# A change to a kernel

A Trainium2 kernel in raw Bass. Each change is traced through the code before it is run; then its result is given, and at the end why.

## The inputs

From the reference program:

~~~python
D_MODEL = 1024
BATCH = 1
SEQ = 256
DEPTH = 1
HEAD_DIM = 64
RET_W = 3 * D_MODEL // 8
RET_HEADS = RET_W // HEAD_DIM
HGRN_W = 3 * D_MODEL // 8
HGRN_HEADS = HGRN_W // HEAD_DIM
HGRN_DK = HEAD_DIM
GLA_W = D_MODEL // 4
GLA_HEADS = GLA_W // HEAD_DIM
GLA_DK = HEAD_DIM // 2
GLA_QK = GLA_HEADS * GLA_DK
GLA_GATE_RANK = 16
GLA_TAU = 16.0
D_MIX = RET_W + HGRN_W + GLA_W
CHUNK = 64
ROPE_BASE = 10000.0
EPS = 1e-6
F_MIN = 1e-30
N_GROUPS = 4
EXPERTS_PER_GROUP = 8
N_EXPERTS = N_GROUPS * EXPERTS_PER_GROUP
TOP_K_INNER = 2
D_EXPERT = D_MODEL // 4
N_MOD = 6
IN_PROJ_SIZES = (RET_W,) * 4 + (HGRN_W,) * 4 + (GLA_QK, GLA_QK, GLA_W, GLA_W, GLA_GATE_RANK)
IN_PROJ_DIM = sum(IN_PROJ_SIZES)
DEPTH_2 = 2
SSM_EXPAND = 2
SSM_D_INNER = SSM_EXPAND * D_MODEL
SSM_HEAD_DIM = 64
SSM_HEADS = SSM_D_INNER // SSM_HEAD_DIM
SSM_GROUPS = 4
SSM_STATE = 128
SSM_CONV = 4
SSM_CHUNK = 128
SSM_CONV_DIM = SSM_D_INNER + 2 * SSM_GROUPS * SSM_STATE
ATT_HEAD_DIM = 64
REL_BUCKETS = 32
def setup_inputs(seed=0):
    out = dict(first_inputs(seed))
    for name, value in second_inputs(seed + 1).items():
        if name != "x":
            out[name + "_2"] = value
    return out
def setup_inputs(seed=0):
    import zlib
    import numpy as np
    out = dict(_drawn_inputs(seed))
    spreads = {}
    factors = {'norm_mix': 4.782,
     'norm_ffn': 4.519,
     'ret_norm': 6.799,
     'hgrn_norm': 8.0,
     'gla_wa2': 3.099,
     'gla_ba': 6.058,
     'gla_norm': 8.0,
     'router_group_b': 8.0,
     'router_expert_b': 6.1,
     'norm_mix_g_2': 2.903,
     'norm_ffn_g_2': 3.069,
     'hy_conv_b_2': 8.0,
     'hy_d_skip_2': 32.8,
     'hy_ssm_norm_g_2': 4.72,
     'rel_table_2': 8.0,
     'cv_b_pw1_2': 8.0,
     'cv_b_dw_2': 8.0,
     'cv_ln_g_2': 5.306,
     'cv_ln_b_2': 31.939,
     'cv_b_pw2_2': 23.661}
    for name, (base, spread) in spreads.items():
        noise = np.random.default_rng([zlib.crc32(name.encode()), seed]).standard_normal(out[name].shape)
        drawn = base * np.exp(spread * noise) if base else spread * noise
        out[name] = jnp.asarray(drawn.astype(out[name].dtype))
    for name, factor in factors.items():
        out[name] = (out[name] * factor).astype(out[name].dtype)
    return out
~~~

## The kernel

This version passes the check below. Parts that the changes do not touch are left out, as marked.

~~~python
from contextlib import ExitStack
import concourse.bass as bass
from concourse import mybir
F32 = mybir.dt.float32
I32 = mybir.dt.int32
ALU = mybir.AluOpType
ACT = mybir.ActivationFunctionType
AX = mybir.AxisListType
ds = bass.ds
P = 128
D = 1024
S = 256
TT = S // P
KT = D // P
# ... lines 15 to 22 stand in the diff
RET_H, HGRN_H, GLA_H, GLA_DK = 6, 6, 4, 32
# ... lines 24 to 26 left out
GROUPS, PER_GROUP, EXPERTS, SLOTS = 4, 8, 32, 32
LEVELS = 8
SSM_IN, SSM_H, SSM_G, STATE, CONV = 2048, 32, 4, 128, 4
# ... lines 30 to 32 left out
TAPS = 31
# ... lines 34 to 37 left out
        self.sem, self.n = sem, 0
# ... lines 39 to 42 left out
def _program(nc, t, out, top):
    serial = [0]
    phase_sems = []
    def lasting_sem(name):
        return top.enter_context(nc.semaphore(name))
    def pool_dma_sem(name):
        serial[0] += 1
        return top.enter_context(nc.semaphore(f"{name}_{serial[0]}"))
    def sem(name):
        serial[0] += 1
        scope = ExitStack()
        s = scope.enter_context(nc.semaphore(f"{name}_{serial[0]}"))
        phase_sems.append((scope, s))
        return s
# ... lines 57 to 64 left out
        for scope, _ in reversed(old):
            scope.close()
    def sb(scope, name, shape, dt=F32, side=None):
        serial[0] += 1
        return scope.enter_context(nc.sbuf_tensor(f"{name}_{serial[0]}", shape, dt, side=side))
    def bc(ap, axis, n):
        v = ap.unsqueeze(axis)
        shape = list(v.shape)
        shape[axis] = n
        return v.broadcast_to(shape)
    ring = sb(top, "ring", [P, RING, 8 * CW])
    X = sb(top, "X", [P, TT, D])
    HT = sb(top, "HT", [P, KT, S])
    ident = sb(top, "ident", [P, P])
# ... lines 79 to 85 left out
    PS = top.enter_context(nc.psum_tensor("PS", [P, 8, 512], F32))
# ... lines 87 to 91 left out
        def step(ins):
            marks.n += 1
            ins.then_inc(marks.sem, 1)
            eng.wait_ge(marks.sem, marks.n)
# ... lines 96 to 121 left out
    QUAD = 4
    QUADS = EXPERTS // QUAD
# ... lines 124 to 154 left out
    segment("pw1", [pk(t["cv_w_pw1"][0], h * D + c * CW) for c in range(4) for h in range(2)])
# ... lines 156 to 162 stand in the diff
            place = j % EARLY
            return place if place >= RING else (segs["moe"].base + place) % RING
        return n % RING
    slots, before, turns, last_in = [], [], [], {}
    for n in range(len(stream)):
        slots.append(slot_of(n))
        before.append(last_in.get(slots[n]))
# ... lines 170 to 177 stand in the diff
            sp.wait_ge(used, before[n] + 1)
        shape = source.shape
        dst = slot_tile(n).rearrange("p (a b) -> p a b", b=shape[2])
        sp.dma_start(dst, source).then_inc(landed[slots[n]], 16)
    sent_early = set()
    def send_early(sp, n):
        send(sp, stream[n], n)
        sent_early.add(n)
    def send_until(sp, end, ahead=RING):
        stop = min(end + ahead, len(stream))
        while sent[0] < stop:
            if sent[0] not in sent_early:
                send(sp, stream[sent[0]], sent[0])
            sent[0] += 1
# ... lines 192 to 196 left out
    def carve(slab, at, shape):
        n = 1
        for d in shape:
            n *= d
        v = slab[:, at:at + n]
        names = "abcd"[:len(shape)]
        if len(shape) == 1:
            return v
        return v.rearrange("p (" + " ".join(names) + ") -> p " + " ".join(names),
                           **dict(zip(names[1:], shape[1:])))
    NR = GROUPS + EXPERTS
# ... lines 208 to 211 left out
    slot_no = sb(early, "slot_numbers", [P, SLOTS])
    r_small = pool_dma_sem("r_small")
    extra[0] = sb(early, "ring_extra", [P, EXTRA, 8 * CW])
    slab = extra[0][:].rearrange("p a b -> p (a b)")
    moe_base = segs["moe"].base
    with ExitStack() as scope:
# ... lines 218 to 227 left out
        QT = carve(rope, 4 * RET_W, [6, S])
# ... lines 229 to 237 left out
        QL, KL = halves[:, :, 0], halves[:, :, 1]
        suf = sb(scope, "suffix", [P, 2, S])
        level_mask = sb(scope, "level_mask", [P, LEVELS, P])
        GW = sb(scope, "gated_weights", [P, 2, 2, 3, P])
# ... lines 242 to 246 left out
        acc = carve(accs, 0, [2, 2 * D])
# ... lines 248 to 325 left out
        lb_in, lb_e, ang, trig, made, fac, gsc, gmask, gval = (
            sem("lb_in"), sem("lb_e"), sem("ang"), sem("trig"), sem("g_made"), [sem(f"g_level{m}") for m in range(4)],
            sem("g_scores"), sem("g_masked"), sem("g_values"))
# ... lines 329 to 334 left out
        def level_factors(eng, step, m, l, free=None):
# ... lines 336 to 352 left out
        with nc.allow_non_contiguous_dma(reason="a few small vectors"), nc.Block() as block:
            @block.sync
            def _(sp):
# ... lines 356 to 373 left out
                for s in range(NS):
# ... lines 375 to 390 left out
                    if s == 13:
# ... lines 392 to 397 stand in the diff
                    if s == 16:
# ... lines 399 to 776 left out
            def _(dve):
# ... lines 778 to 961 left out
                for g in range(4):
# ... lines 963 to 967 left out
                    part = GW[:].rearrange("p a b c d -> p (a b c d)")[:, (g % 2) * 512:(g % 2 + 1) * 512]
# ... lines 969 to 971 left out
                    step(dve.tensor_tensor(part, PS[:, OUT_BANKS[g], :], gate_a[:, nh * 512:(nh + 1) * 512], ALU.mult))
                    dve.tensor_tensor(xc, xc, part, ALU.add).then_inc(out_t, 1)
# ... lines 974 to 982 stand in the diff
        lg = sb(scope, "logits", [P, TT, NR])
# ... lines 984 to 986 left out
        em = sb(scope, "by_group", [P, TT, EXPERTS])
        member = sb(scope, "member", [P, TT, EXPERTS])
        place = sb(scope, "place", [P, TT, EXPERTS])
        keep = sb(scope, "past_slots", [P, TT, EXPERTS])
        most = sb(scope, "most", [P, 2])
# ... lines 992 to 1003 stand in the diff
        rest_at = EXPERTS * S + 24 * CW
# ... lines 1005 to 1007 left out
        x_turned, xt_dve, xt_act, wr_ok, made, squared, meaned, rooted, normed = (
# ... lines 1009 to 1011 left out
        xin, xout, ranked, picked, heavied, put_ps, put_mv, left = (
            sem("r_expin"), sem("r_expout"), sem("r_ranked"), sem("r_picked"), sem("r_heavy"), sem("r_putps"),
            sem("r_put"), sem("r_left"))
        gathered, hs_ready, silu_ready, hid_ready, turned, hidT_ready, scattered, added, y_moved = (
            sem("m_gathered"), sem("m_hs"), sem("m_silu"), sem("m_hid"), sem("m_turned"), sem("m_hidT"),
            sem("m_scattered"), sem("m_added"), sem("m_y"))
# ... lines 1018 to 1024 left out
        base = segs["moe"].base
        assert base + QC * QUADS == segs["hy_x"].base and QC <= EARLY
        scale, shift = mod[:, 3, :], mod[:, 2, :]
        FINAL = 2 * (QUADS - 1)
        LAST_PIECES = [(i, h, 6 + h if i == 0 else h) for h in range(2) for i in range(TT)]
        def item(q, kind, e):
            return base + q * QC + "gud".index(kind) * QUAD + e
        def if_some(eng):
            return eng.If(eng.value_load(some_left[0:1, 0:1], min_val=0, max_val=1) > 0)
# ... lines 1034 to 1039 stand in the diff
                send_until(sp, segs["hy_x"].base)
# ... lines 1041 to 1049 left out
            def _(pe):
# ... lines 1051 to 1074 left out
                pe.matmul(PS[:, 3, 0:EXPERTS], ones[:], member[:, 1, :], start=False, stop=True).then_inc(made, 1)
                def gather(q, half):
                    for k in range(4):
# ... lines 1078 to 1095 stand in the diff
                    w = [w_slot(item(q, "gu"[j], e)) for e in range(QUAD)]
                    for k in range(KT):
                        for e in range(QUAD):
# ... lines 1099 to 1101 left out
                            if k == KT - 1:
# ... lines 1103 to 1108 stand in the diff
                def down(q):
                    for e in range(QUAD):
# ... lines 1111 to 1123 left out
                def last_down(h):
# ... lines 1125 to 1132 left out
                    for f in range(2):
                        for e in range(QUAD):
                            mm = pe.matmul(PS[e * SLOTS:(e + 1) * SLOTS, 4 + h, :], hidT[:, f, e * SLOTS:(e + 1) * SLOTS],
                                           w[e // 2][:, 2 * (e % 2) + f, :], start=(f == 0), stop=(f == 1))
                            if f == 1 and e % 2:
# ... lines 1138 to 1147 stand in the diff
                pe.wait_ge(picked, 1)
                gather(0, 0)
                gather(0, 1)
                for q in range(QUADS):
                    pe.wait_ge(hs_ready, q * 2 + 2)
# ... lines 1153 to 1172 stand in the diff
                last_down(1)
# ... lines 1174 to 1181 stand in the diff
                    pe.wait_ge(go, 1)
# ... lines 1183 to 1212 left out
            def _(act):
# ... lines 1214 to 1225 left out
                act.wait_ge(xin, 2)
# ... lines 1227 to 1237 stand in the diff
                act.wait_ge(left, 1)
# ... lines 1239 to 1245 left out
            def _(dve):
# ... lines 1247 to 1308 left out
                for i in range(TT):
                    last = dve.tensor_tensor(em[:, i, :].rearrange("p (g e) -> p g e", g=GROUPS),
                                             bc(g4[:, 2, i, :], 2, PER_GROUP), bc(e8[:, 7, i, :], 1, GROUPS), ALU.mult)
                step(last)
                dve.wait_ge(made, RANKS)
# ... lines 1314 to 1330 stand in the diff
                        for k in range(4):
                            c = 4 * half + k
                            last = dve.tensor_scalar(hs[:, c, :], PS[:, half, k * P:(k + 1) * P], scale[:, c:c + 1],
                                                     shift[:, c:c + 1], ALU.mult, ALU.add)
                        last.then_inc(hs_ready, 1)
                def activate(q):
                    dve.wait_ge(silu_ready, q + 1)
                    dve.tensor_tensor(hid, PS[:, 2, CW:2 * CW], silu, ALU.mult).then_inc(hid_ready, 1)
                def gate_rows(q):
                    dve.wait_ge(used, item(q, "d", QUAD - 1) + 1)
                    dve.tensor_tensor(ys, PS[:, 4:6, :].rearrange("p b n -> p (b n)"), gate_b[:], ALU.mult)\
                        .then_inc(y_moved, 1)
                def add(h, q):
                    dve.wait_ge(scattered, q * 2 + h + 1)
# ... lines 1345 to 1353 stand in the diff
                    if q:
                        add(0, q - 1)
                        add(1, q - 1)
# ... lines 1357 to 1363 stand in the diff
                    part = slice(h * 512, (h + 1) * 512)
                    dve.tensor_tensor(ys[:, part], PS[:, 4 + h, :], gate_b[:, part], ALU.mult).then_inc(y_moved, 1)
                dve.wait_ge(added, FINAL)
                for n, (i, h, bank) in enumerate(LAST_PIECES):
                    dve.wait_ge(scattered, FINAL + n + 1)
                    part = X[:, i, h * 512:(h + 1) * 512]
                    ins = dve.tensor_tensor(part, part, PS[:, bank, :], ALU.add)
                ins.then_inc(go, 1)
# ... lines 1372 to 1408 left out
    with ExitStack() as scope:
        YT = sb(scope, "y_T", [P, 3 * KT, S])
        KTT = sb(scope, "att_k", [P, KT, S])
        V = sb(scope, "att_v", [P, TT, KV_H * HD])
        rows_q = sb(scope, "rows_q", [P, 4 * D])
        acc = carve(rows_q, 0, [2, 2 * D])
        QT = carve(rows_q, 0, [2, 2 * ATT_G, S])
# ... lines 1416 to 1419 left out
        PT = carve(x_scores, 12 * S, [2, 384])
# ... lines 1421 to 1425 left out
        BT = carve(cum_bias, 0, [4, ATT_G, S])
# ... lines 1427 to 1429 left out
        RX = carve(rx_zb, 0, [3, 2, S + CONV - 1])
# ... lines 1431 to 1459 left out
        small, stored = pool_dma_sem("a_small"), pool_dma_sem("a_stored")
# ... lines 1461 to 1479 left out
        SMALLS = 16 * 15
# ... lines 1481 to 1491 left out
        base = segs["hy_x"].base
# ... lines 1493 to 1506 left out
        (evac, made, moved1, e_in, e_out, la_ok, conv, conv_tap, silud, xturned, xready) = (
            sem("h_evac"), sem("h_made"), sem("h_moved"), sem("h_ein"), sem("h_eout"), sem("h_la"),
            sem("h_conv"), sem("h_tap"), sem("h_silu"), sem("h_xturned"), sem("h_xready"))
# ... lines 1510 to 1533 left out
        with nc.Block() as block:
# ... lines 1535 to 1902 left out
                def convolve(s):
                    dve.wait_ge(evac, s + 1)
                    if s == 0:
                        dve.wait_ge(padded, 1)
                    for j in range(CONV):
                        for m in range(2):
                            tile = 2 * XORDER[s] + m
                            w = convT[:, j * XT + tile:j * XT + tile + 1]
                            a = conv_tiles(s)[:, m, :]
                            if j == 0:
                                ins = dve.tensor_scalar(a, RX[:, s % 3, m, 0:S], w,
                                                        convT[:, CONV * XT + tile:CONV * XT + tile + 1], ALU.mult, ALU.add)
                            else:
                                dve.wait_ge(conv_tap, s * 2 * CONV + 2 * (j - 1) + m + 1)
                                ins = dve.scalar_tensor_tensor(out=a, in0=RX[:, s % 3, m, j:j + S], scalar=w, in1=a,
                                                               op0=ALU.mult, op1=ALU.add)
                            ins.then_inc(conv_tap, 1)
                    dve.wait_ge(conv_tap, (s + 1) * 2 * CONV)
                    dve.sem_inc(conv, 1)
# ... lines 1922 to 2075 left out
            def _(pool):
# ... lines 2077 to 2098 left out
                for s, q in QUARTERS:
# ... lines 2100 to 2133 left out
                    if q == 3 and Z0 + 1 <= s <= NP:
# ... lines 2135 to 2143 left out
                        ins.then_inc(gained, 1)
    release_sems(retired)
    tail = ExitStack()
    acc = sb(tail, "ada_acc", [P, 3, 2 * D])
    stage_conv = sb(tail, "ada_stage", [P, 12 * D])
    stage = carve(stage_conv, 0, [3, 2 * D])
    NSEV = FFN_CHUNKS - 2
    wsum = carve(stage_conv, 6 * D, [2, 3, 4, CW])
    gate_pre = sb(tail, "gate_pre", [P, 2, CW])
# ... lines 2153 to 2159 stand in the diff
    conv_rest = KT * (S + U0) + 2 * D * TT
# ... lines 2161 to 2172 stand in the diff
    xn = sb(tail, "xn", [P, TT, D])
    tmp = sb(tail, "gated", [P, 2, 512])
    raw = sb(tail, "vec_raw", [P, 3, P])
# ... lines 2176 to 2184 stand in the diff
    sums = sb(tail, "norm_sums", [P, TT, 4])
# ... lines 2186 to 2192 stand in the diff
    made, moved = sem("t_made"), sem("t_moved")
    VECTORS, ROWS, COLUMNS, GATE_A, MEAN, GATE_B, VARIANCE = range(1, 8)
# ... lines 2195 to 2200 left out
    hid_ready, silu_ready, downed, gated, x_done = (
# ... lines 2202 to 2211 stand in the diff
# ... lines 2212 to 2233 left out
    def tap_weight(m, j):
        c = j * KT + m
        return vec[:, c // HALF, c % HALF:c % HALF + 1]
# ... lines 2237 to 2244 left out
    with nc.Block() as block:
        @block.sync
        def _(sp):
            def ffn(f, source):
                assert sent[0] == FFN_BASE[f] + RING
                with sp.Fori(0, PAIRS - 1) as i:
                    for j in range(6):
                        idx = RING + j
                        kind, e = order[idx]
                        sp.wait_ge(used, FFN_BASE[f] + idx - RING + 1 + i * 6)
                        src = source(kind, e + i * 2)
                        n = FFN_BASE[f] + idx
                        dst = ring[:, n % RING, :].rearrange("p (a b) -> p a b", b=src.shape[2])
                        sp.dma_start(dst, src).then_inc(landed[n % RING], 16)
# ... lines 2259 to 2275 stand in the diff
                for h in range(2):
# ... lines 2277 to 2281 left out
        def _(pe):
# ... lines 2283 to 2311 left out
            def last_down(f, n, par):
                w = w_slot(n, D)
                for i, h in pieces():
# ... lines 2315 to 2317 left out
                    if (i, h) != (TT - 1, 1):
# ... lines 2319 to 2325 stand in the diff
            def product(dst, lhs, rhs):
# ... lines 2327 to 2421 left out
            def modulation_columns():
# ... lines 2423 to 2426 left out
                mm.then_inc(made, 1)
            def gate_rows(group, half, bank):
                for r in range(2):
                    c0 = half * D + r * 512
                    mm = pe.matmul(PS[:, bank + r, :], ones[:], acc[:, group, c0:c0 + 512], start=True, stop=True)
                mm.then_inc(made, 1)
# ... lines 2433 to 2449 stand in the diff
            gate_rows(1, 0, 0)
            turn(1)
            for f in range(KT):
                q = 2 * (f // 2)
                dst = PS[:, conv_bank(f), :].rearrange("p (a b) -> p a b", a=2)
                if f == 2:
                    pe.wait_ge(moved, M_GATE_A)
                if f >= 4:
                    pe.wait_ge(glued, f - 3)
# ... lines 2459 to 2466 left out
                else:
                    arrive(pe, B_PW1 + q + 1)
# ... lines 2469 to 2489 stand in the diff
                for m in range(4 * half, 4 * half + 4):
                    mm = pe.matmul(PS[:, 7, 0:S], meanw[:], SQ[:, m, :], start=(m == 0), stop=(m == KT - 1))
            mm.then_inc(made, 1)
# ... lines 2493 to 2507 left out
        def _(act):
# ... lines 2509 to 2521 left out
            def ffn(f):
# ... lines 2523 to 2538 left out
                whole_silu(LAST_E, 0)
# ... lines 2540 to 2546 stand in the diff
            squares(0, 8)
            root(1, 8)
# ... lines 2549 to 2554 stand in the diff
                    act.wait_ge(used, B_PW1 + f + 1)
                if f >= 2:
# ... lines 2557 to 2567 stand in the diff
                    .then_inc(sqd, 1)
# ... lines 2569 to 2571 left out
            for m in range(KT):
                act.wait_ge(spread_out, m + 1)
                act.activation(SQ[:, m, :], CA[:, m, :], ACT.Silu, scale=vb[:, 24 + m:25 + m],
                               bias=vb[:, 32 + m:33 + m]).then_inc(silud, 1)
# ... lines 2576 to 2590 left out
        def _(dve):
            step = stepper(dve, dve_step)
            def mean(n, at):
                if n:
                    dve.wait_ge(squared, SQUARES[n + 1])
                dve.tensor_scalar(stat[:, at + 2:at + 4], stat[:, at:at + 2], 1.0 / D, EPS, ALU.mult, ALU.add)\
                    .then_inc(meaned, 1)
# ... lines 2598 to 2723 left out
            dve.wait_ge(made, GATE_A)
            dve.tensor_copy(gate_a[:], PS[:, 0:2, :].rearrange("p a b -> p (a b)")).then_inc(moved, 1)
            def glu(f):
# ... lines 2727 to 2756 stand in the diff
            glu(2)
            convolve(1, 2, 3, 20)
            glu(4)
# ... lines 2760 to 2765 stand in the diff
                dve.tensor_tensor(part, part, bc(PS[:, 6, 0:S], 1, 4), ALU.subtract).then_inc(centred, 1)
            dve.wait_ge(made, VARIANCE)
# ... lines 2768 to 2771 left out
            for m in range(KT):
                dve.tensor_tensor(CA[:, m, :], CA[:, m, :], rstd[:, 2, :], ALU.mult).then_inc(spread_out, 1)
# ... lines 2774 to 2808 left out
        def _(pool):
            step = stepper(pool, pool_step)
            with nc.allow_non_contiguous_dma(reason="small vectors"):
                taps = t["cv_w_dw"][0].rearrange("j (m p) -> (j m) p", p=P)
                loads = [(cv[:], t["c_2"][0].rearrange("(p k) -> p k", k=KT)),
# ... lines 2814 to 2817 left out
                         (raw[16:24, 2, :], t["cv_b_dw"][0].rearrange("(m p) -> m p", p=P)),
# ... lines 2819 to 2826 stand in the diff
            pool.memset(acc[:], 0.0).then_inc(zeroed, 1)
# ... lines 2828 to 2838 left out
                        .then_inc(arrived[j], 16)
# ... lines 2840 to 2851 stand in the diff
            for i in range(TT):
                pool.tensor_tensor(X[:, i, :], X[:, i, :], b2[:], ALU.add).then_inc(biased_x, 1)
    tail.close()
def _constants(np):
# ... lines 2856 to 2876 left out
    gsel = np.repeat(np.eye(ATT_G), KV_H, axis=1)
    order = np.tile(16.0 - np.arange(16), (P, 1))
# ... lines 2879 to 2885 stand in the diff
          "router_expert_w", "router_expert_b", "expert_w_gate", "expert_w_up", "expert_w_down",
# ... lines 2887 to 2891 left out
def kernel(**inputs):
# ... lines 2893 to 2904 stand in the diff
        ap = nc.dram_tensor(f"in_{name}", a.shape, mybir.dt.from_np(a.dtype), kind="ExternalInput").ap()
# ... lines 2906 to 2910 left out
~~~

## The check

Each version is built for the chip and then run in the instruction-level simulator with its race detector on. The run must end, and the outputs must be finite and agree with the reference within bounds. A version can fail by a data race, a semaphore race, a deadlock, NaN or inf, wrong values, a read of memory that it has not written, or a refusal by the build. The simulator fills memory that was never written with NaN and refuses most reads of bytes that still belong to an earlier tile. The race detector takes semaphore waits and drains, with what follows from them, as order. Queue order serves between TensorE's matmuls and transposes, except in the row-tile case below; on another engine it does not order a compute instruction's write after an earlier compute instruction's read, whatever the distance. It also counts as data races, when nothing orders them, two engines on one PSUM bank and 32-partition quadrant, reads included; two matmuls from different row tiles of one tiling mode into one bank and quadrant; and two Pool instructions in which different Q7 cores both read or both write the same 16 partitions, the cores being counted from each operand's start partition. A wait on an engine's compute instruction covers its earlier compute instructions. Most reads of SBUF or PSUM bytes last written under another tensor's name are refused, padding included.

## Change 1, to the kernel above

~~~diff
--- before.py
+++ after.py
@@ -15,8 +15,10 @@
 HD = 64
 CW = 256
 RING = 6
-EXTRA = 11
-EARLY = RING + EXTRA + 1
+EXTRA = 12
+MORE = 2
+HT_PLACE = RING + EXTRA
+EARLY = RING + EXTRA + 1 + MORE
 EPS = 1e-6
 F_MIN = 1e-30
 RET_W, HGRN_W, GLA_W = 384, 384, 256
@@ -156,7 +158,7 @@
     segment("pw2", [kp(t["cv_w_pw2"][0], c * CW) for c in range(4)])
     segment("ffn1", [ffn_source(1)(k, e) for k, e in expert_order(FFN_CHUNKS)])
     sent = [0]
-    extra = [None]
+    extra, more = [None], [None]
     def slot_of(n):
         j = n - segs["moe"].base
         if 0 <= j < QC * QUADS:
@@ -170,8 +172,10 @@
         turns.append(1 if before[n] is None else turns[before[n]] + 1)
         last_in[slots[n]] = n
     def slot_tile(n):
-        if slots[n] == EARLY - 1:
+        if slots[n] == HT_PLACE:
             return HT[:].rearrange("p a b -> p (a b)")
+        if slots[n] > HT_PLACE:
+            return more[0][:, slots[n] - HT_PLACE - 1, :]
         return ring[:, slots[n], :] if slots[n] < RING else extra[0][:, slots[n] - RING, :]
     def send(sp, source, n):
         if before[n] is not None:
@@ -392,6 +396,7 @@
                         sp.wait_ge(gsc, 3 * LV)
                         send_early(sp, moe_base + 9)
                     if s == 14:
+                        send_early(sp, moe_base + 17)
                         sp.wait_ge(cols_1, 1)
                         for j in (12, 13):
                             send_early(sp, moe_base + j)
@@ -974,9 +979,11 @@
     retired = retire_sems()
     with ExitStack() as scope:
         xn = sb(scope, "normed", [P, TT, KT, P])
-        pick = sb(scope, "pick", [P, TT, EXPERTS, SLOTS])
-        put = sb(scope, "put", [P, QUADS, S])
-        heavy = sb(scope, "weighted_pick", [P, TT, EXPERTS, SLOTS])
+        pick = sb(scope, "pick", [P, 2, TT, QUAD, SLOTS])
+        put = sb(scope, "put", [P, 2, S])
+        heavy = sb(scope, "weighted_pick", [P, TT, QUAD, SLOTS])
+        more[0] = sb(scope, "ring_more", [P, MORE, 8 * CW])
+        rows_work = sb(scope, "rows_work", [P, D + 2 * CW + 2 * P])
         hs = sb(scope, "slot_rows", [P, KT, QUAD * SLOTS])
         rest = sb(scope, "rest_T", [EXPERTS, S])
         some_left = sb(scope, "some_left", [P, 1], I32)
@@ -992,12 +999,10 @@
         shift_sum = sb(scope, "shift_sum", [P, NR])
         idle = sb(scope, "table_words", [P, 4])
         XR = HT
-        pick_flat = pick[:].rearrange("p i e s -> p (i e s)")
-        wr_s = carve(pick_flat, 0, [KT, NR])
-        wr_t = carve(pick_flat, KT * NR, [KT, NR])
-        heavy_flat = heavy[:].rearrange("p i e s -> p (i e s)")
-        ys, silu, hid = carve(heavy_flat, 0, [D]), carve(heavy_flat, D, [CW]), carve(heavy_flat, D + CW, [CW])
-        hidT = carve(heavy_flat, D + 2 * CW, [2, P])
+        wr_s = carve(rows_work[:], 0, [KT, NR])
+        wr_t = carve(rows_work[:], KT * NR, [KT, NR])
+        ys, silu, hid = (carve(rows_work[:], 0, [D]), carve(rows_work[:], D, [CW]), carve(rows_work[:], D + CW, [CW]))
+        hidT = carve(rows_work[:], D + 2 * CW, [2, P])
         fg = gate_a
         rest_rows = carve(slab, 0, [EXPERTS, S])
         rest_w = carve(slab, EXPERTS * S, [3, 8 * CW])
@@ -1034,6 +1039,8 @@
         with nc.Block() as block:
             @block.sync
             def _(sp):
+                for j in range(MORE):
+                    send_early(sp, base + HT_PLACE + 1 + j)
                 sp.dma_start(fg[:], t["norm_final"].partition_broadcast(P)).then_inc(fg_in, 16)
                 sp.wait_ge(made, LOGITS)
                 send_until(sp, base, EARLY)
@@ -1078,18 +1085,17 @@
                         for i in range(TT):
                             v = xn[:, i, 4 * half + k, :]
                             mm = pe.matmul(PS[:, half, k * P:(k + 1) * P], v,
-                                           pick[:, i, q * QUAD:(q + 1) * QUAD, :].rearrange("p e s -> p (e s)"),
+                                           pick[:, q % 2, i].rearrange("p e s -> p (e s)"),
                                            start=(i == 0), stop=(i == TT - 1))
                     mm.then_inc(gathered, 1)
-                def turn_heavy():
-                    for q in range(QUADS):
-                        if q >= 4:
-                            pe.wait_ge(put_mv, q - 3)
-                        for i in range(TT):
-                            mm = pe.transpose(PS[:, 4 + q % 4, i * P:(i + 1) * P],
-                                              heavy[:, i, q * QUAD:(q + 1) * QUAD, :].rearrange("p e s -> p (e s)"),
-                                              ident[:])
-                        mm.then_inc(put_ps, 1)
+                def turn_heavy(q):
+                    pe.wait_ge(heavied, q + 1)
+                    if q:
+                        pe.wait_ge(put_mv, q)
+                    for i in range(TT):
+                        mm = pe.transpose(PS[:, 3, S + i * P:S + (i + 1) * P], heavy[:, i].rearrange("p e s -> p (e s)"),
+                                          ident[:])
+                    mm.then_inc(put_ps, 1)
                 def up_gate(j, q):
                     for e in range(QUAD):
                         arrive(pe, item(q, "gu"[j], e))
@@ -1103,6 +1109,7 @@
                                 mm.then_inc(used, 1)
                 def turn(q):
                     pe.wait_ge(hid_ready, q + 1)
+                    pe.wait_ge(put_mv, q + 1)
                     for f in range(2):
                         mm = pe.transpose(PS[:, 3, f * P:(f + 1) * P], hid[:, f * P:(f + 1) * P], ident[:])
                     mm.then_inc(turned, 1)
@@ -1138,10 +1145,11 @@
                                 mm.then_inc(used, 1)
                 def scatter(h, q):
                     pe.wait_ge(y_moved, q + 1)
+                    pe.wait_ge(put_mv, q + 1)
                     if q or h:
                         pe.wait_ge(added, q * 2 + h)
                     for i in range(TT):
-                        mm = pe.matmul(PS[:, 6 + i, :], put[:, q, i * P:(i + 1) * P], ys[:, h * 512:(h + 1) * 512],
+                        mm = pe.matmul(PS[:, 6 + i, :], put[:, q % 2, i * P:(i + 1) * P], ys[:, h * 512:(h + 1) * 512],
                                        start=True, stop=True)
                     mm.then_inc(scattered, 1)
                 pe.wait_ge(normed, TT)
@@ -1153,20 +1161,16 @@
                     up_gate(0, q)
                     if q:
                         scatter(0, q - 1)
-                    else:
-                        pe.wait_ge(heavied, TT)
-                        turn_heavy()
                     up_gate(1, q)
                     if q:
                         scatter(1, q - 1)
+                    turn_heavy(q)
                     if q < QUADS - 1:
-                        pe.wait_ge(picked, 2)
+                        pe.wait_ge(picked, q + 2)
                         gather(q + 1, 0)
                     turn(q)
                     if q < QUADS - 1:
                         gather(q + 1, 1)
-                    if q == 0:
-                        pe.wait_ge(put_mv, QUADS)
                     if q < QUADS - 1:
                         down(q)
                 last_down(0)
@@ -1174,8 +1178,9 @@
                 pe.wait_ge(added, FINAL)
                 for i, h, bank in LAST_PIECES:
                     if i == 0:
+                        pe.wait_ge(put_mv, QUADS)
                         pe.wait_ge(y_moved, QUADS + h)
-                    pe.matmul(PS[:, bank, :], put[:, QUADS - 1, i * P:(i + 1) * P], ys[:, h * 512:(h + 1) * 512],
+                    pe.matmul(PS[:, bank, :], put[:, (QUADS - 1) % 2, i * P:(i + 1) * P], ys[:, h * 512:(h + 1) * 512],
                               start=True, stop=True).then_inc(scattered, 1)
                 pe.wait_ge(left, 1)
                 with if_some(pe):
@@ -1227,11 +1232,12 @@
                 act.activation(s1[:, 6, :], s1[:, 6, :], ACT.Exp).then_inc(xout, 1)
                 act.activation(idle[:, 2:3], ident[:, 0:1], ACT.Silu)
                 for q in range(QUADS):
-                    act.wait_ge(put_ps, q + 1)
-                    act.activation(put[:, q, :], PS[:, 4 + q % 4, 0:S], ACT.Copy).then_inc(put_mv, 1)
-                for q in range(QUADS):
                     act.wait_ge(used, item(q, "u", QUAD - 1) + 1)
                     act.activation(silu, PS[:, 2, 0:CW], ACT.Silu).then_inc(silu_ready, 1)
+                    act.wait_ge(put_ps, q + 1)
+                    if q >= 2:
+                        act.wait_ge(scattered, 2 * (q - 1))
+                    act.activation(put[:, q % 2, :], PS[:, 3, S:2 * S], ACT.Copy).then_inc(put_mv, 1)
                     act.wait_ge(turned, q + 1)
                     act.activation(hidT, PS[:, 3, 0:CW].rearrange("p (f s) -> p f s", f=2), ACT.Copy).then_inc(hidT_ready, 1)
                 act.activation(idle[:, 3:4], ident[:, 0:1], ACT.Sqrt)
@@ -1314,17 +1320,26 @@
                 step(dve.tensor_tensor(place[:], PS[:, 2, 0:2 * EXPERTS].rearrange("p (i e) -> p i e", i=TT), member[:],
                                        ALU.mult))
                 step(dve.tensor_scalar(place[:], place[:], -1.0, None, ALU.add))
-                def choose(e0, e1):
-                    n = e1 - e0
+                def choose(q):
+                    part = slice(q * QUAD, (q + 1) * QUAD)
+                    if q >= 2:
+                        dve.wait_ge(gathered, 2 * (q - 1))
                     for i in range(TT):
-                        ins = dve.tensor_tensor(pick[:, i, e0:e1, :], bc(place[:, i, e0:e1], 2, SLOTS), bc(slot_no[:], 1, n),
+                        ins = dve.tensor_tensor(pick[:, q % 2, i], bc(place[:, i, part], 2, SLOTS), bc(slot_no[:], 1, QUAD),
                                                 ALU.is_equal)
                     ins.then_inc(picked, 1)
-                choose(0, QUAD)
+                def weight(q):
+                    dve.wait_ge(picked, q + 1)
+                    if q:
+                        dve.wait_ge(put_ps, q)
+                    for i in range(TT):
+                        ins = dve.tensor_tensor(heavy[:, i], pick[:, q % 2, i],
+                                                bc(em[:, i, q * QUAD:(q + 1) * QUAD], 2, SLOTS), ALU.mult)
+                    ins.then_inc(heavied, 1)
+                choose(0)
                 step(dve.tensor_reduce(most[:, 0:1], PS[:, 3, 0:EXPERTS], AX.X, ALU.max))
                 step(dve.tensor_scalar(most[:, 1:2], most[:, 0:1], float(SLOTS), None, ALU.is_gt))
                 dve.tensor_copy(some_left[:], most[:, 1:2]).then_inc(left, 1)
-                choose(QUAD, EXPERTS)
                 def make_rows(q):
                     for half in range(2):
                         dve.wait_ge(gathered, q * 2 + half + 1)
@@ -1345,9 +1360,8 @@
                     part = X[:, :, h * 512:(h + 1) * 512]
                     dve.tensor_tensor(part, part, PS[:, 6:8, :], ALU.add).then_inc(added, 1)
                 make_rows(0)
-                dve.wait_ge(picked, 2)
-                for i in range(TT):
-                    dve.tensor_tensor(heavy[:, i], pick[:, i], bc(em[:, i, :], 2, SLOTS), ALU.mult).then_inc(heavied, 1)
+                weight(0)
+                choose(1)
                 step(dve.tensor_scalar(keep[:], place[:], float(SLOTS), None, ALU.is_ge))
                 dve.tensor_tensor(keep[:], keep[:], em[:], ALU.mult)
                 for q in range(QUADS):
@@ -1357,7 +1371,9 @@
                     activate(q)
                     if q < QUADS - 1:
                         make_rows(q + 1)
-                    if q < QUADS - 1:
+                        weight(q + 1)
+                        if q + 2 < QUADS:
+                            choose(q + 2)
                         gate_rows(q)
                 for h in range(2):
                     dve.wait_ge(used, item(QUADS - 1, "d", 2 * h + 1) + 1)
@@ -2153,7 +2169,7 @@
     up_pre = sb(tail, "up_pre", [P, 3, CW])
     gate_act = sb(tail, "gate_act", [P, 2, 2, CW])
     hid_rows = sb(tail, "hid_rows", [P, 2, 2, CW])
-    U0 = TAPS
+    U0 = TAPS - 1
     UP = carve(stage_conv, 0, [KT, S + U0])
     CA = carve(stage_conv, KT * (S + U0), [KT, S])
     SQ = carve(stage_conv, KT * (S + U0) + D * TT, [KT, S])
@@ -2161,12 +2177,6 @@
     SG = carve(stage_conv, conv_rest, [2, S])
     chains = carve(stage_conv, conv_rest + 2 * S, [2, S])
     rstd = carve(stage_conv, conv_rest + 6 * S, [3, S])
-    SHIFTS, STEPS, COLS = 4, 8, 32
-    RW = S + SHIFTS * (STEPS - 1)
-    PE_TILES, PE_BANKS, RSLOTS = (1, 3, 5, 7), (7, 4, 5, 3), 3
-    shifted = carve(stage_conv, conv_rest + 9 * S, [RSLOTS, P // COLS, RW])
-    tap_blocks = carve(acc[:].rearrange("p a b -> p (a b)"), 0, [len(PE_TILES), STEPS, P])
-    up_dram = nc.dram_tensor("glu_rows", (len(PE_TILES), P, S + U0), F32, kind="Internal").ap()
     ada_rows = sb(tail, "ada_rows", [P, D])
     silu = sb(tail, "silu", [P, 2, 2, S])
     hid = sb(tail, "hid", [P, 2, 2, S])
@@ -2176,9 +2186,9 @@
     vec = sb(tail, "vec_T", [P, 3, P])
     b2 = sb(tail, "pw2_bias", [P, D])
     fg = sb(tail, "final_gain", [P, D])
-    hsum = sb(tail, "half_sums", [P, 4, 4, P])
-    tap_cols = sb(tail, "tap_cols", [P, KT, STEPS * (P // COLS)])
-    one_block = sb(tail, "one_block", [P, COLS])
+    DIAGS = 20
+    diag = sb(tail, "tap_diag", [P, DIAGS, P])
+    hsum = diag[:, 0:16, :].rearrange("p (a b) n -> p a b n", b=4)
     meanw = sb(tail, "mean_weights", [P, P])
     cv = sb(tail, "ada_c", [P, KT])
     gains = sb(tail, "ada_gain", [P, 2, KT])
@@ -2186,7 +2196,10 @@
     idle = sb(tail, "table_words", [P, 7])
     vb = vec[:, 2, :]
     HALF = TAPS * KT // 2
-    SMALLS = 16 * 13
+    C_TILES = ((0, 1), (2, 3), (4, 5), (6, 7))
+    PE_TILES, PE_BANKS = (1, 3, 5), (7, 4, 5)
+    SHARED = 9
+    PE_TAPS = 2 * TAPS + SHARED
     B_PW1, B_PW2 = segs["pw1"].base, segs["pw2"].base
     small, zeroed, biased, silu_c = pool_dma_sem("t_small"), sem("t_zeroed"), pool_dma_sem("t_biased"), sem("t_c")
     arrived, ada_summed = [pool_dma_sem(f"t_arrived{j}") for j in range(6)], sem("t_summed")
@@ -2202,10 +2215,9 @@
         sem("f_hid"), sem("f_silu"), sem("f_downed"), sem("f_gated"), sem("f_x"))
     SQUARES = (0, 0, TT, 5 * TT, 6 * TT)
     FFN_BASE = (segs["ffn0"].base, segs["ffn1"].base)
-    sg_ready, glued, chained, tapped, blocks_ready, conv_used, pe_moved = (
-        sem("c_sg"), sem("c_glu"), sem("c_chain"), sem("c_tapped"), sem("c_blocks"),
-        sem("c_conv_used"), sem("c_pe_moved"))
-    up_out, up_in = pool_dma_sem("c_up_out"), [pool_dma_sem(f"c_up_in{r}") for r in range(RSLOTS)]
+    sg_ready, glued, chained, tapped, diag_ready, diag_used, pe_moved = (
+        sem("c_sg"), sem("c_glu"), sem("c_chain"), sem("c_tapped"), sem("c_diag"),
+        sem("c_diag_used"), sem("c_pe_moved"))
     pw_half = sem("c_pw_half")
     centred, sqd, var_ready, var_rooted, inverted, spread_out, silud = (
         sem("l_centred"), sem("l_sq"), sem("l_vready"), sem("l_rooted"), sem("l_inverted"), sem("l_scaled"),
@@ -2259,17 +2271,7 @@
                 sent[0] += 6 * (PAIRS - 1)
                 send_until(sp, FFN_BASE[f] + len(order))
             ffn(0, ffn_source(0))
-            for at, m in enumerate(PE_TILES):
-                send_until(sp, B_PW1 + m + 1)
-                sp.wait_ge(glued, m + 1)
-                sp.dma_start(up_dram[at], UP[:, m, :]).then_inc(up_out, 16)
-                sp.wait_ge(up_out, 16 * (at + 1))
-                if at >= RSLOTS:
-                    sp.wait_ge(conv_used, at - RSLOTS + 1)
-                for j in range(SHIFTS):
-                    src = bass.AP(tensor=up_dram.tensor, offset=at * P * (S + U0) + j,
-                                  ap=[[S + U0, COLS], [COLS * (S + U0), P // COLS], [1, RW]])
-                    sp.dma_start(shifted[j * COLS:(j + 1) * COLS, at % RSLOTS], src).then_inc(up_in[at % RSLOTS], 16)
+            send_until(sp, B_PW1 + 8)
             send_until(sp, B_PW2 + 4)
             ffn(1, ffn_source(1))
             for i in range(TT):
@@ -2319,7 +2321,7 @@
                         mm.then_inc(downed, 1)
                 mm.then_inc(used, 1)
             def turn_vectors():
-                pe.wait_ge(small, SMALLS)
+                pe.wait_ge(small, 16 * 11)
                 for j, n in enumerate((HALF, HALF, 40)):
                     mm = pe.transpose(PS[:, 7, j * P:j * P + n], raw[0:n, j, :], ident[0:n, 0:n])
                 mm.then_inc(made, 1)
@@ -2433,17 +2435,15 @@
             def mean(m, first=False, last=False):
                 return pe.matmul(PS[:, 6, 0:S], meanw[:], CA[:, m, :], start=first, stop=last)
             def convolve(at):
-                pe.wait_ge(blocks_ready, at + 1)
-                pe.wait_ge(up_in[at % RSLOTS], 16 * SHIFTS * (at // RSLOTS + 1))
-                if at == 3:
-                    pe.wait_ge(glued, 6)
-                for j in range(STEPS):
-                    for g in range(P // COLS):
-                        part = slice(g * COLS, (g + 1) * COLS)
-                        mm = pe.matmul(PS[part, PE_BANKS[at], 0:S], tap_blocks[:, at, j, part],
-                                       shifted[:, at % RSLOTS, g, j * SHIFTS:j * SHIFTS + S],
-                                       start=(j == 0), stop=(j == STEPS - 1), tile_position=(0, g * COLS))
-                mm.then_inc(conv_used, 1)
+                m = PE_TILES[at]
+                taps = TAPS if at < 2 else SHARED
+                for j in range(taps):
+                    n = at * TAPS + j
+                    pe.wait_ge(diag_ready, n + 1)
+                    if j == 0:
+                        pe.wait_ge(glued, m + 1)
+                    pe.matmul(PS[:, PE_BANKS[at], 0:S], diag[:, n % DIAGS, :], UP[:, m, j:j + S], start=(j == 0),
+                              stop=(j == taps - 1)).then_inc(diag_used, 1)
             turn(0)
             ffn(0, 0, turn_vectors, modulation_rows)
             modulation_columns()
@@ -2469,21 +2469,19 @@
                 half_rows(B_PW1 + q + 1, dst[:, 1], f % 2).then_inc(pw_half if f % 2 == 0 else used, 1)
             convolve(0)
             convolve(1)
-            convolve(2)
             pe.wait_ge(tapped, 3)
             mean(0, first=True)
             mean(2)
             mean(4)
+            convolve(2)
+            pe.wait_ge(tapped, 5)
+            mean(6)
+            mean(7)
             pe.wait_ge(pe_moved, 2)
             mean(1)
             mean(3)
-            convolve(3)
-            pe.wait_ge(pe_moved, 3)
-            mean(5)
-            pe.wait_ge(tapped, 4)
-            mean(6)
-            pe.wait_ge(pe_moved, 4)
-            mean(7, last=True).then_inc(made, 1)
+            pe.wait_ge(tapped, 6)
+            mean(5, last=True).then_inc(made, 1)
             gate_rows(2, 1, 0)
             for half in range(2):
                 pe.wait_ge(sqd, half + 1)
@@ -2540,7 +2538,7 @@
                 move_hid(LAST_E - 1)
             root(0, 0)
             turn(0, mod[:, 3, :], mod[:, 2, :])
-            act.wait_ge(small, SMALLS)
+            act.wait_ge(small, 16 * 11)
             act.activation(cv[:], cv[:], ACT.Silu).then_inc(silu_c, 1)
             ffn(0)
             act.activation(idle[:, 0:1], ident[:, 0:1], ACT.Sqrt)
@@ -2549,6 +2547,11 @@
             act.wait_ge(moved, M_COLUMNS)
             turn(1, mod[:, 1, :], mod[:, 0, :])
             act.activation(idle[:, 1:2], ident[:, 0:1], ACT.Sigmoid)
+            def make_diag(n):
+                if n >= DIAGS:
+                    act.wait_ge(diag_used, n - DIAGS + 1)
+                act.activation(diag[:, n % DIAGS, :], ident[:], ACT.Copy,
+                               scale=tap_weight(PE_TILES[n // TAPS], n % TAPS)).then_inc(diag_ready, 1)
             for f in range(KT):
                 act.wait_ge(pw_half, f // 2 + 1)
                 if f % 2:
@@ -2557,11 +2560,20 @@
                     act.wait_ge(glued, f - 1)
                 act.activation(SG[:, f % 2, :], PS[:, conv_bank(f), S:2 * S], ACT.Sigmoid, bias=vb[:, 8 + f:9 + f])\
                     .then_inc(sg_ready, 1)
+                if 1 <= f <= 4:
+                    for n in range(DIAGS // 4 * (f - 1), DIAGS // 4 * f):
+                        make_diag(n)
             act.activation(idle[:, 2:3], ident[:, 0:1], ACT.Sqrt)
-            for at, m in enumerate(PE_TILES):
-                act.wait_ge(conv_used, at + 1)
+            def move_tile(at):
+                m = PE_TILES[at]
+                act.wait_ge(diag_used, (at + 1) * TAPS)
                 act.activation(CA[:, m, :], PS[:, PE_BANKS[at], 0:S], ACT.Identity, bias=vb[:, 16 + m:17 + m])\
                     .then_inc(pe_moved, 1)
+            for n in range(DIAGS, PE_TAPS):
+                make_diag(n)
+                if n == TAPS + DIAGS - 1:
+                    move_tile(0)
+            move_tile(1)
             for half in range(2):
                 act.wait_ge(centred, half + 1)
                 act.activation(SQ[:, 4 * half:4 * half + 4, :], CA[:, 4 * half:4 * half + 4, :], ACT.Square)\
@@ -2727,30 +2739,35 @@
                 dve.wait_ge(sg_ready, f + 1)
                 dve.scalar_tensor_tensor(out=UP[:, f, U0:], in0=PS[:, conv_bank(f), 0:S], scalar=vb[:, f:f + 1],
                                          in1=SG[:, f % 2, :], op0=ALU.add, op1=ALU.mult).then_inc(glued, 1)
-            def convolve(at, m, between, after):
+            def convolve(at, m, between=None, after=0, j0=0):
                 dve.wait_ge(glued, m + 1)
-                at_chain = at * (TAPS + 2)
-                for j in range(TAPS):
-                    if j == after:
+                at_chain = at * (TAPS + 2) - j0
+                for j in range(j0, TAPS):
+                    if between is not None and j == after:
                         glu(between)
                     w = tap_weight(m, j)
-                    dst = CA[:, m, :] if j % 3 == 0 else chains[:, j % 3 - 1, :]
-                    src = UP[:, m, j + 1:j + 1 + S]
+                    c = (j - j0) % 3
+                    dst = CA[:, m, :] if c == 0 else chains[:, c - 1, :]
                     if j == 0:
-                        ins = dve.tensor_scalar(dst, src, w, vb[:, 16 + m:17 + m], ALU.mult, ALU.add)
-                    elif j < 3:
+                        ins = dve.tensor_scalar(dst, UP[:, m, 0:S], w, vb[:, 16 + m:17 + m], ALU.mult, ALU.add)
+                    elif j < j0 + 3:
                         if at:
-                            dve.wait_ge(chained, at_chain)
-                        ins = dve.tensor_scalar(dst, src, w, None, ALU.mult)
+                            dve.wait_ge(chained, at * (TAPS + 2))
+                        ins = dve.tensor_scalar(dst, UP[:, m, j:j + S], w, None, ALU.mult)
                     else:
                         dve.wait_ge(chained, at_chain + j - 2)
-                        ins = dve.scalar_tensor_tensor(out=dst, in0=src, scalar=w, in1=dst, op0=ALU.mult, op1=ALU.add)
+                        ins = dve.scalar_tensor_tensor(out=dst, in0=UP[:, m, j:j + S], scalar=w, in1=dst, op0=ALU.mult,
+                                                       op1=ALU.add)
                     ins.then_inc(chained, 1)
                 dve.wait_ge(chained, at_chain + TAPS)
                 dve.tensor_tensor(chains[:, 0, :], chains[:, 0, :], chains[:, 1, :], ALU.add).then_inc(chained, 1)
                 dve.wait_ge(chained, at_chain + TAPS + 1)
                 dve.tensor_tensor(CA[:, m, :], CA[:, m, :], chains[:, 0, :], ALU.add).then_inc(chained, 1)
                 dve.wait_ge(chained, at_chain + TAPS + 2)
+                if j0:
+                    dve.wait_ge(diag_used, PE_TAPS)
+                    step(dve.scalar_tensor_tensor(out=CA[:, m, :], in0=PS[:, PE_BANKS[2], 0:S], scalar=vb[:, 16 + m:17 + m],
+                                                  in1=CA[:, m, :], op0=ALU.add, op1=ALU.add))
                 dve.sem_inc(tapped, 1)
             glu(0)
             convolve(0, 0, 1, 18)
@@ -2760,6 +2777,8 @@
             convolve(2, 4, 5, 20)
             glu(6)
             convolve(3, 6, 7, 20)
+            convolve(4, 7)
+            convolve(5, PE_TILES[2], j0=SHARED)
             dve.wait_ge(made, MEAN)
             for half in range(2):
                 part = CA[:, 4 * half:4 * half + 4, :]
@@ -2819,8 +2838,7 @@
                          (raw[24:32, 2, :], t["cv_ln_g"][0].rearrange("(m p) -> m p", p=P)),
                          (raw[32:40, 2, :], t["cv_ln_b"][0].rearrange("(m p) -> m p", p=P)),
                          (b2[:], t["cv_b_pw2"][0].partition_broadcast(P)),
-                         (fg[:], t["final_norm_g"].partition_broadcast(P)),
-                         (tap_cols[:], t["tap_cols"]), (one_block[:], t["const_one_block"])]
+                         (fg[:], t["final_norm_g"].partition_broadcast(P))]
                 for dst, src in loads:
                     pool.dma_start(dst, src).then_inc(small, 16)
             pool.wait_ge(left, 4)
@@ -2840,12 +2858,6 @@
             fetch(0, True)
             with pool.Fori(1, PAIRS) as i:
                 fetch(i)
-            pool.wait_ge(small, SMALLS)
-            pool.wait_ge(made, GATE_A)
-            for at, m in enumerate(PE_TILES):
-                n = STEPS * (P // COLS)
-                pool.tensor_tensor(tap_blocks[:, at].rearrange("p j (g c) -> p (j g) c", c=COLS), bc(one_block[:], 1, n),
-                                   bc(tap_cols[:, m, :], 2, COLS), ALU.mult).then_inc(blocks_ready, 1)
             pool.wait_ge(moved, M_GATE_A)
             pool.wait_ge(scaled, 2 * TT)
             step(pool.tensor_tensor(b2[:], b2[:], gate_a[:], ALU.mult))
@@ -2879,7 +2891,6 @@
     out = {"ident": np.eye(P), "pairs": pairs, "levels": levels, "decay": decay, "freq": np.tile(freq, (P, 1)),
            "onehot": onehot, "gmask": gmask, "gsel": gsel, "order": order,
            "slots": np.tile(np.arange(SLOTS), (P, 1)), "headmean": np.kron(np.eye(2), np.full((HD, HD), 1.0 / HD))}
-    out["one_block"] = np.tile(np.eye(32), (4, 1))
     return {f"const_{k}": np.ascontiguousarray(v, dtype=np.float32) for k, v in out.items()}
 _FIRST = ["x", "c", "positions", "w_ada", "b_ada", "norm_mix", "norm_ffn", "w_in", "ret_norm", "hgrn_norm",
           "hgrn_lb_logits", "gla_wa2", "gla_ba", "gla_norm", "w_out", "router_group_w", "router_group_b",
@@ -2893,12 +2904,10 @@
     import numpy as np
     import concourse.bacc as bacc
     from concourse.bass_utils import run_bass_kernel_spmd
-    nc = bacc.Bacc("TRN2", target_bir_lowering=False, num_devices=1)
+    nc = bacc.Bacc("TRN2", target_bir_lowering=False, num_devices=1, dynamic_dma_scratch_size=4096)
     arrays, t = {}, {}
     sources = {n: inputs[n] for n in _FIRST + _SECOND}
     sources.update(_constants(np))
-    taps = np.concatenate([np.zeros((1, D), np.float32), np.asarray(inputs["cv_w_dw_2"], np.float32)[0]])
-    sources["tap_cols"] = taps.reshape(8, 4, KT, 4, 32).transpose(1, 4, 2, 0, 3).reshape(P, KT, 32)
     for name, value in sources.items():
         a = np.ascontiguousarray(value)
         arrays[f"in_{name}"] = a
~~~

### Trace

1. The hunks in order.
 - Ring: EXTRA 12, MORE 2, HT_PLACE 18, EARLY 21; `slot_tile` gains `more`; item 17 is sent at s == 14.
 - MoE storage: `pick`, `put` and `heavy` shrink to per-quad buffers; `ring_more` and `rows_work` are new; `wr_s`, `wr_t`, `ys`, `silu`, `hid`, `hidT` move to `rows_work`.
 - MoE order: `turn_heavy(q)` goes to bank 3, columns 256:512, once per quad; `put_mv`, `picked`, `heavied`, `put_ps` count quads.
 - Tail: U0 becomes 30; the DRAM shift path and row of column tiles go away; `diag` (20 slots, `hsum` a view of it) feeds PE matmuls for tiles 1, 3 and 9 taps of tile 5; DVE does tile 7 and the rest of tile 5.
 - `small` target is 16*11; the Pool block with its two waits goes; the builder gets `dynamic_dma_scratch_size=4096`.

2. Slots. Places 0..5 lie in ring, 6..17 in `extra` (indices 0..11 of 12), 18 in HT, 19 and 20 in `more` 0 and 1. Item 18 still goes after `sp.wait_ge(made, LOGITS)`, when HT has been read. Items 19 and 20 go into `more`, places that no earlier item used. Item 17 uses new slot 11, words 22528..24575. `rest_w` starts at 14336 and ends at 20480, inside the slab. Reuse waits `used` through `before[n]`: item 21 has place 0, item 39 place 18, whose predecessor is 18. The length of `landed` is in left-out lines.

3. Space. In the MoE scope `pick` goes 8192 to 2048 B, `put` 8192 to 2048, `heavy` 8192 to 1024: 19456 B freed. Added are 16384 (`more`), 7168 (`rows_work`) and 8192 (`extra`): 31744. The growth is 12288 B, and the Trainium skill's SBUF page puts the descriptor scratch at 16 KiB, so cutting it to 4096 frees exactly 12288 B. The earlier scope grows by 8192 only. The tail grows 10240 - 8192 - 1024 - 128 = 896 B. The sum holds if the scratch argument acts as named. Whether a smaller Pool ring holds every Pool DMA cannot be formed from these lines.

4. `rows_work` contents. `wr_s` and `wr_t` take words 0..575, `ys` 0..1023, `silu` to 1279, `hid` to 1535, `hidT` to 1791. Does `ys` overwrite weights still read? The first `ys` write waits for quad 0's down matmuls, long after the logits matmuls on PE. Each piece is written by its own engine before its read.

5. `pick` reuse. `choose(0)` makes picked 1, `weight(0)` heavied 1, `choose(1)` picked 2. In trip q = 0 DVE runs `weight(1)`, waiting picked 2 and put_ps 1, then `choose(2)` into half 0, waiting gathered 2, so PE's gathers of quad 0 are finished. Can `choose(2)` overwrite what DVE's own `weight(0)` reads? Queue order does not serve there. put_ps 1 follows `pe.wait_ge(heavied, 1)`, which follows `weight(0)`, and DVE waited for put_ps 1 in `weight(1)`. Trip q = 5 repeats this with put_ps 6 and gathered 12. That chain orders each trip.

6. `heavy` reuse. `weight(q)` waits put_ps q, which is raised by the last transpose of quad q-1. Its write after PE's read is ordered.

7. Bank 3. Writers are the member counts, `turn_heavy` and `turn`; readers are DVE's `most` and ACT. The `most` reduction precedes `weight(0)`, and `turn_heavy(0)` waits heavied 1. `turn_heavy(q)` waits put_mv q, while ACT's `hidT` read of quad q-1 was needed by `down(q-1)`, whose opening lines are left out but whose operand is `hidT`. `turn(q)` waits put_mv q+1, so ACT's read of columns 256:512 is over before PE writes columns 0:256. No collision appears.

8. `put` reuse. ACT at q = 2 waits scattered 2, both scatters of quad 0; at q = 7 it waits 12, quad 5. `scatter(h, q)` waits put_mv q+1, and the last pieces wait put_mv 8 and read half 1, which quad 7 wrote.

9. Deadlock in this loop. PE at q = 0: gate, up, `turn_heavy(0)` (heavied 1 already given), gather(1,0) with picked 2 given, then `turn(0)`, needing hid_ready 1 and put_mv 1. ACT gives silu_ready 1 from `used`, then put_mv 1 from put_ps 1; DVE gives hid_ready. DVE `make_rows(1)` needs gathered 3 and 4, issued before and just after `turn(0)`. At q = 7, heavied 8 came in DVE's trip 6. ACT's wait on scattered 12 is met by `scatter(1, 5)`, issued in PE's trip 6. Nothing waits in a circle.

10. Taps. With U0 = 30, `UP[:, m, j:j + S]` at j = 30 ends at 286, the row length, and tap j sees t + j - 30, the same shift as before with 31 and j + 1. PE: n runs 0..30, 31..61, 62..70; PE_TAPS = 71. Slot n % 20 is rewritten after diag_used n - 19, exactly tap n - 20. ACT makes n = 0..19 during f = 1..4, five each, then 20..70. `move_tile(0)` follows n = 50, whose own wait is 31, so it passes at once. `move_tile(1)` waits 62, which PE's `convolve(0)` and `convolve(1)` give before PE's pe_moved wait, so both progress.

11. DVE counts. Tile 7: at = 4, chained 132 to 165. Tile 5: `at_chain` = 165 - 9 = 156; j = 9, 10, 11 wait 165 and start CA and two chains; j = 12 waits 166, the j = 9 write. Twenty-two taps reach 187 = 156 + 31; the sums bring 188 and 189. The PE part has no bias and the final add puts in vb[16 + 5] once, after diag_used 71. It has one PSUM input, legal on VectorE. tapped reaches 6; PE asks 3, 5, 6 in that order, and `convolve(2)` on PE comes between 3 and 5, before DVE needs 71.

12. PSUM in the tail. Bank 5 is written under glued 6. The old tap matmuls also used 7, 4 and 5, but that alone closes nothing: the f loop's `conv_bank` is left out. Its reuse wait of glued f - 3 shows a cycle of four, and banks 0 and 1 are guarded at f = 2 by the gate move, which fits banks 0..3. Mean stays in 6, and variance in 7 starts after sqd, which follows tile 1's move through centring.

13. `hsum` inside `diag`. Could ACT's first diagonal at f = 1 meet a live half sum? ACT has waited moved M_COLUMNS and PE's pw_half, both after the modulation work. The direct readers are in left-out lines.

14. Removed Pool waits. Pool reads `b2`, loaded under `small`. It now waits moved M_GATE_A, from DVE after made GATE_A, from PE after `pe.wait_ge(small, 16 * 11)` in `turn_vectors`. Thirteen loads less two are eleven, so all have landed. gate_a is covered by the same wait.

15. Weighing. The riskiest new access is `choose(q + 2)` overwriting the pick half that `weight(q)` read; `dve.wait_ge(put_ps, q)` in `weight` closes it. What remains is unseen: total SBUF, the smaller scratch, direct hsum readers. No printed line leads to a failure, so a pass is the forecast.

Verdict before the run: it passes the check (chance of passing: 79 in 100).

### Result

The version passed the check. It also gave the right result on a Trainium2 chip.

## Why change 1 passed

A near version failed with a data race:

~~~text
PsumBankConflict: PSUM bank conflict (core 0): PE WRITE(PS) and the earlier Activation READ(PS) both use PSUM bank 3, partitions 0-31, and nothing orders them: the earlier instruction is Activation instruction #67 and engine PE is only synchronized with Activation instructions through #66.
Prior Instruction I-3426 : ACT Activation wait:S[r_putps_154]>=1 out=[dt.float32@put_122_set:[[512, 128], [1, 256]]] in=[dt.float32@PS_set+1792:[[4096, 128], [1, 256]], 0, 1, 0] func=ActivationFunctionType.Copy  update:S[r_put_155]++1
[cut]
~~~

From that version to this one:

~~~diff
--- before.py
+++ after.py
@@ -1110,4 +1110,5 @@
                 def turn(q):
                     pe.wait_ge(hid_ready, q + 1)
+                    pe.wait_ge(put_mv, q + 1)
                     for f in range(2):
                         mm = pe.transpose(PS[:, 3, f * P:(f + 1) * P], hid[:, f * P:(f + 1) * P], ident[:])
~~~

The place most easily broken is PSUM bank 3. The change moves the weighted-pick transposes to `PS[:, 3, S + i * P:S + (i + 1) * P]`, while `turn(q)` writes columns 0 to 255 of the same bank.

ACT issues the Silu activation of quad q, then the `put` copy out of bank 3. `hid_ready` comes from DVE after `silu_ready`, so it covers ACT only through the Silu. `pe.wait_ge(put_mv, q + 1)` in `turn` covers the `put` copy too.

The near version lacked only that line. Its message names ACT #67, the copy waiting on `r_putps` at 1 and reading `PS_set+1792`: 3 * 512 + 256, so bank 3, quad 0. PE was synchronized only through #66, likely the quad 0 Silu. The PE write is not printed; likely it is the transpose in `turn(0)`.

The deciding rule is in the stated check and the message: two engines on one bank and quadrant need an order, though their columns differ. The Trainium skill's PSUM page says such an overlap raises a hardware error on the chip. The near version on a chip is not run.

In the kernel before the change these transposes used banks 4 to 7, apart from `turn`'s bank 3.

The trace in hindsight. The forecast was right. Step 7 decided it: it names put_mv q + 1 in `turn(q)` as what ends ACT's read of columns 256:512 before PE writes 0:256. Step 15 ranked the pick half as riskiest, but both risks had been closed.

Step 2 is false in "`rest_w` starts at 14336 and ends at 20480": it is carved at EXPERTS * S = 8192 and ends at 14336.

Step 7's `hidT` order, step 12's `conv_bank` and step 13's `hsum` readers rested on left-out lines; step 3's scratch saving rested on an assumption. The passing result settles that the build had space and that the checker found no fault there. The chip run gave the right result.

To carry over. When a change moves one product into a PSUM bank that another step already uses, check that each TensorE write waits for every other engine's read of that bank and quadrant, disjoint columns included. A wait that reaches the reader's engine must cover the read itself, not only an earlier instruction there.
